# A change to a kernel

A Trainium2 kernel in raw Bass for eight cores. Each change is traced through the code before it is run; then its result is given, and at the end why.

## The inputs

From the reference program:

~~~python
D_MODEL = 1024
BATCH = 1
SEQ = 2048
DEPTH = 2
CHUNK = 64
Q_BLOCK = 128
N_A_LAYERS = DEPTH // 2
N_B_LAYERS = DEPTH - N_A_LAYERS
A_HEADS = 8
A_NOPE = 128
A_ROPE = 64
A_VDIM = 128
A_QK = A_NOPE + A_ROPE
A_Q_LORA = 384
A_KV_LORA = 256
A_WIDTH = A_HEADS * A_VDIM
A_IN = A_Q_LORA + A_KV_LORA + A_ROPE + A_WIDTH
ROPE_THETA = 10000.0
B_Q_HEADS = 16
B_KV_HEADS = 2
B_GROUP = B_Q_HEADS // B_KV_HEADS
B_HEAD_DIM = 64
B_WIDTH = B_Q_HEADS * B_HEAD_DIM
B_KV_WIDTH = B_KV_HEADS * B_HEAD_DIM
WINDOW = 128
WIN_CHUNKS = WINDOW // CHUNK
NUM_BUCKETS = 32
MAX_DISTANCE = 128
DEEPNORM_ALPHA = (2 * DEPTH) ** 0.25
DEEPNORM_BETA = (8 * DEPTH) ** -0.25
NORM_EPS = 1e-5
MASK_VALUE = -1e30
kernel_name = "yoco_mla_swa_sink_deepnorm"
_drawn_inputs = setup_inputs
def setup_inputs(seed: int = 0) -> dict:
    key = jax.random.key(seed)
    ks = jax.random.split(key, 14)
    f32 = jnp.float32
    nrm = lambda k, shape, scale: jax.random.normal(k, shape, f32) * scale
    return {
        "x": nrm(ks[0], (BATCH, SEQ, D_MODEL), 1.0),
        "w_in_a": nrm(ks[1], (N_A_LAYERS, D_MODEL, A_IN), D_MODEL ** -0.5),
        "q_norm_a": 1.0 + nrm(ks[2], (N_A_LAYERS, A_Q_LORA), 0.02),
        "kv_norm_a": 1.0 + nrm(ks[3], (N_A_LAYERS, A_KV_LORA), 0.02),
        "w_uq_a": nrm(ks[4], (N_A_LAYERS, A_Q_LORA, A_HEADS * A_QK), A_Q_LORA ** -0.5),
        "w_ukv_a": nrm(ks[5], (N_A_LAYERS, A_KV_LORA, A_HEADS * (A_NOPE + A_VDIM)), A_KV_LORA ** -0.5),
        "w_o_a": nrm(ks[6], (N_A_LAYERS, A_WIDTH, D_MODEL), A_WIDTH ** -0.5 * DEEPNORM_BETA),
        "w_kv_shared": nrm(ks[7], (D_MODEL, 2 * B_KV_WIDTH), D_MODEL ** -0.5),
        "w_in_b": nrm(ks[8], (N_B_LAYERS, D_MODEL, 2 * B_WIDTH), D_MODEL ** -0.5),
        "sinks_b": nrm(ks[9], (N_B_LAYERS, B_Q_HEADS), 0.5),
        "w_o_b": nrm(ks[10], (N_B_LAYERS, B_WIDTH, D_MODEL), B_WIDTH ** -0.5 * DEEPNORM_BETA),
        "rel_bias_table": nrm(ks[11], (NUM_BUCKETS, B_Q_HEADS), 0.2),
        "ln_gain": 1.0 + nrm(ks[12], (DEPTH, D_MODEL), 0.02),
        "ln_bias": nrm(ks[13], (DEPTH, D_MODEL), 0.02),
    }
def setup_inputs(seed=0):
    import zlib
    import numpy as np
    out = dict(_drawn_inputs(seed))
    spreads = {}
    factors = {'w_in_a': 2.914,
     'q_norm_a': 8.0,
     'kv_norm_a': 8.0,
     'w_uq_a': 3.316,
     'w_ukv_a': 2.898,
     'w_o_a': 2.892,
     'sinks_b': 38.97,
     'rel_bias_table': 8.0}
    for name, (base, spread) in spreads.items():
        noise = np.random.default_rng([zlib.crc32(name.encode()), seed]).standard_normal(out[name].shape)
        drawn = base * np.exp(spread * noise) if base else spread * noise
        out[name] = __import__('jax').numpy.asarray(drawn.astype(out[name].dtype))
    for name, factor in factors.items():
        out[name] = (out[name] * factor).astype(out[name].dtype)
    return out
~~~

## The kernel

This version passes the check below. Parts that the changes do not touch are left out, as marked.

~~~python
import math
import numpy as np
import concourse.bass as bass
from concourse import mybir
F32 = mybir.dt.float32
F32R = mybir.dt.float32r
ALU = mybir.AluOpType
ACT = mybir.ActivationFunctionType
AX = mybir.AxisListType
P = 128
D = 1024
S = 2048
NCORES = 8
KD = D // P
CH = 512
# ... lines 16 to 20 left out
Q_LORA, KV_LORA, ROPE, NOPE, VD, HA = 384, 256, 64, 128, 128, 8
QT, KT = Q_LORA // P, KV_LORA // P
HALF = ROPE // 2
GATE0 = Q_LORA + KV_LORA + ROPE
SCALE = float(NOPE + ROPE) ** -0.5
OWN = S // NCORES
BLOCKS = OWN // P + 1
NQ = BLOCKS * P
FIRST = S // P - BLOCKS
# ... lines 30 to 32 left out
HB, BD, GROUPS, BUCKETS = 16, 64, 2, 32
BAND = 2 * P
LINE = 3 * P
PAIRS = HB // 2
LEAD = KD
XR = 12
OR = 3
NOWN = QT + KD
# ... lines 41 to 46 stand in the diff
    if count > 0:
        eng.wait_ge(sem, count)
def product(nc, out, wh, wl, ah, al, first, last):
    nc.tensor.matmul(out, wh, ah, start=first, stop=False)
    nc.tensor.matmul(out, wh, al, start=False, stop=False)
    return nc.tensor.matmul(out, wl, ah, start=False, stop=last)
def attention_steps():
# ... lines 54 to 61 left out
    def behind(h, i, work):
# ... lines 63 to 70 left out
        for n in range(max(len(work), len(softmax))):
            last = softmax[n // every:n // every + 1] if (n + 1) % every == 0 else []
# ... lines 73 to 89 left out
def build(nc, x_t, x_rows_in, w_kv_a, w_own, gains, key_turn_in, key_table_in, key_mask_in, query_mask_in, w_u, w_up, w_ring, w_kv,
# ... lines 91 to 93 left out
    def at(name, where, shape, dt=F32):
        return nc.alloc_sbuf_tensor_at(name, shape, dt, offset=BASE + int(where * KB))
# ... lines 96 to 119 left out
    small = lambda name, n, shape: at(name, 220 + n / 32, shape)
# ... lines 121 to 146 left out
    w_raw, w_lo = ([at(f"w_{x}{s}", a, [P, D], dt) for s, (a, _) in enumerate(ring)] for x, dt in (("raw", F32), ("lo", F32R)))
    w_hi = [at(f"w_hi{s}", a, [P, D], F32R) for s, (_, a) in enumerate(ring)]
    g_hi, g_lo = (at(f"gated_{x}", a, [P, HA, NQ], F32R) for x, a in (("hi", 158), ("lo", 170)))
    kvw_raw, kvw_lo = (at(x, 137, [P, 2, KD, P], dt) for x, dt in (("kvw_raw", F32), ("kvw_lo", F32R)))
    kvw_hi = at("kvw_hi", 64, [P, 2, KD, P], F32R)
    x_own = at("x_own", 72, [P, BLOCKS, D])
# ... lines 153 to 160 stand in the diff
    affine_a = at("affine_a", 206, [P, 2, D])
    sink = at("sink", 214, [P, HB])
    swa_query_mask = at("swa_query_mask", 215, [P, OWN])
    one_hot = at("one_hot", 216, [BUCKETS, LINE])
    rel_tab = at("rel_tab", 217.5, [BUCKETS, HB])
# ... lines 166 to 178 stand in the diff
    sems = lambda name, n: [sem(f"{name}{i}") for i in range(n)]
    WP = KD
    wkv_loaded, wkv_hi_done, wkv_split = sems("wkv_loaded", WP), sem("wkv_hi_done"), sem("wkv_split")
    x_loaded, x_hi_done, x_split, x_used = sems("x_loaded", XR), sem("x_hi_done"), sem("x_split"), sem("x_used")
    own_loaded, own_hi_done, own_split, own_done = sems("own_loaded", OR), sem("own_hi_done"), sem("own_split"), sem("own_done")
    own_read = sem("own_read")
    consts_in, gain_in, table_in, consts_set = sem("consts_in"), sem("gain_in"), sem("table_in"), sem("consts_set")
    mask_in, mask_done, key_mask_done = sem("mask_in"), sem("mask_done"), sem("key_mask_done")
    kv_read, sq_done, sq_split, ssq_done = sem("kv_read"), sem("sq_done"), sem("sq_split"), sem("ssq_done")
    sq_added, sq_hi_done = sem("sq_added"), sem("sq_hi_done")
# ... lines 189 to 191 left out
    rms_done, rinv_k, c_done, c_hi, ckv_split = sem("rms_done"), sem("rinv_k"), sem("c_done"), sem("c_hi"), sem("ckv_split")
    rms_q_done, rinv_q, cq_done, cq_hi_done, cq_split = (
        sem(x) for x in ("rms_q_done", "rinv_q", "cq_done", "cq_hi_done", "cq_split"))
    rk_low, rk_parts, rk_sum, rk_hi, kr_split = (sem(x) for x in ("rk_low", "rk_parts", "rk_sum", "rk_hi", "kr_split"))
# ... lines 196 to 206 left out
    LATE_BLOCK = HA * BLOCKS - 2
# ... lines 208 to 210 left out
    u_loaded, up_loaded, u_hi_done, up_hi_done, u_split, up_split = (
        sem(x) for x in ("u_loaded", "up_loaded", "u_hi_done", "up_hi_done", "u_split", "up_split"))
    work_done, work_hi, work_free = sem("work_done"), sem("work_hi"), sem("work_free")
    score_done, max_done, top_done, neg_done = sem("score_done"), sem("max_done"), sem("top_done"), sem("neg_done")
    exp_done, sum_done, rinv_done, norm_done = sem("exp_done"), sem("sum_done"), sem("rinv_done"), sem("norm_done")
    rq_parts, rq_sum, rq_hi, rq_split = sem("rq_parts"), sem("rq_sum"), sem("rq_hi"), sem("rq_split")
    pv_done, gated_done, zeroed = sem("pv_done"), sem("gated_done"), sem("zeroed")
    w_loaded, w_hi_done, w_split, w_used = sems("w_loaded", WR), sem("w_hi_done"), sem("w_split"), sem("w_used")
    def w_ready(eng, m):
        eng.wait_ge(w_split, m + 1)
    HIGH_FILL = [("w", 1, 0), ("w", 1, 1), ("w", 2, 0), ("w", 2, 1), ("g", 0), ("w", 3, 0), ("w", 3, 1), ("g", 1), ("w", 4, 0),
                 ("w", 4, 1), ("g", 2), ("g", 3), ("g", 4), ("g", 5)]
    LOW_FILL = [(), (), ("w", 1, 0), ("w", 1, 1), ("w", 2, 0), ("w", 2, 1), ("g", 0), ("w", 3, 0), ("w", 3, 1), ("g", 1),
# ... lines 224 to 230 stand in the diff
    x_own_in, affine_in, affine_b_in, tail_in = sems("x_own_in", BLOCKS), sem("affine_in"), sem("affine_b_in"), sem("tail_in")
    half_done, half_added = sem("half_done"), sem("half_added")
    stat_done, mean_done, std_done, rstd_done = sem("stat_done"), sem("mean_done"), sem("std_done"), sem("rstd_done")
    centred, row_done, pool_row_scaled, pool_row_done, out_stored = (
        sem(x) for x in ("centred", "row_done", "pool_row_scaled", "pool_row_done", "out_stored"))
    x_turned, x_turn_hi, x_turn_split = sem("x_turned"), sem("x_turn_hi"), sem("x_turn_split")
    kv_done, k_hi_done, k_done, v_copied, v_turned, v_hi_done, v_done = (
        sem(x) for x in ("kv_done", "k_hi_done", "k_done", "v_copied", "v_turned", "v_hi_done", "v_done"))
    tile_done, gate_b_done, qb_hi_done, qb_split, qmask_done = (
# ... lines 240 to 246 stand in the diff
    last_exp = score_no(HA - 1, BLOCKS - 1, NCH - 1) + 1
    all_pv = HA * KBS
    with nc.Block() as block:
        @block.sync
        def _(sp):
            def load_x(j):
                need(sp, x_used, j - XR + 1)
                sp.dma_start(x_raw[:, j % XR, :], x_t[j]).then_inc(x_loaded[j % XR], 16)
            def load_own(o):
                need(sp, own_done, o - OR + 1)
                sp.dma_start(own_raw[:, o % OR, :, :], w_own[o]).then_inc(own_loaded[o % OR], 16)
            for p in range(WP):
                k = slice(p, p + 1)
# ... lines 260 to 293 left out
            def load_w(m):
                before = m - WR
# ... lines 296 to 321 left out
            for seq, t in enumerate(ORDER):
                sp.dma_start(x_own[:, seq, :], x_rows_in[t]).then_inc(x_own_in[seq], 16)
                if seq == 0:
                    for n, src in enumerate((ln_gain[0], ln_bias[0])):
                        sp.dma_start(affine_a[:, n, :], src.partition_broadcast(P)).then_inc(affine_in, 16)
            sp.wait_ge(g_split, HA)
            sp.dma_start(swa_key_mask[BD:, :], swa_key_mask_in).then_inc(tail_in, 16)
            for n, src in enumerate((ln_gain[1], ln_bias[1])):
                sp.dma_start(affine_b[:, n, :], src.partition_broadcast(P)).then_inc(affine_b_in, 16)
            bands = bass.AP(tensor=line.tensor, offset=P - 1, ap=[[LINE - 1, P], [P * LINE, HB], [1, BAND]])
            def load_bias(n):
                need(sp, swa_max, 4 * (n - 1))
                sp.dma_start(bias[:, n % 2, :, :], bands[:, 2 * n:2 * n + 2, :]).then_inc(bias_in[n % 2], 16)
            for m in range(WR, 2 * KD):
                load_w(m)
            sp.wait_ge(half_done, 2 * BLOCKS)
# ... lines 338 to 347 stand in the diff
                sp.wait_ge(row_done, BLOCKS + n + 1)
                cols = slice(n * CH, (n + 1) * CH)
                sp.dma_start(out[P:, cols], y_rows[:, 2, cols]).then_inc(out_stored, 16)
            sp.wait_ge(out_stored, 48)
        @block.gpsimd
        def _(pool):
# ... lines 354 to 357 left out
            def rotate_key(c):
# ... lines 359 to 362 left out
                pool.tensor_tensor(both, both, key_turn[:, c, :], ALU.mult).then_inc(rk_parts, 1)
# ... lines 364 to 366 left out
            def key_low(c):
                keys = slice(c * CH, (c + 1) * CH)
# ... lines 369 to 391 left out
            def rotate_queries(p):
# ... lines 393 to 399 left out
                for n in range(4):
                    to, from_ = (slice(x * HALF, (x + 1) * HALF) for x in (n, n ^ 1))
                    pool.tensor_tensor(swapped[to], raw[from_], sin[from_], ALU.mult).then_inc(rq_parts, 1)
                    pool.wait_ge(rq_parts, 5 * p + n + 1)
                pool.tensor_tensor(rotated, raw, cos, ALU.mult).then_inc(rq_parts, 1)
                pool.wait_ge(rq_parts, 5 * p + 5)
                pool.tensor_tensor(rotated, rotated, swapped, ALU.add).then_inc(rq_sum, 1)
# ... lines 407 to 410 left out
            for h in range(HA):
                if h + 1 < HA:
                    split_u(h + 1)
                for i in range(BLOCKS):
                    normalise(h, i)
                    if i == 0 and h % 2 == 1 and h + 1 < HA:
# ... lines 417 to 436 stand in the diff
            pool.wait_ge(centred, BLOCKS + 1)
            y = y_rows[:, 1, :]
            pool.tensor_scalar(y, y, rstd[:, BLOCKS % 2, 1:2], 1.0, ALU.mult, ALU.mult).then_inc(pool_row_scaled, 1)
            pool.wait_ge(pool_row_scaled, 1)
            pool.tensor_tensor(y, y, affine_b[:, 1, :], ALU.add).then_inc(pool_row_done, 1)
        @block.tensor
        def _(pe):
# ... lines 444 to 454 left out
            for c in range(NCH):
                need(pe, kv_read, c - 1)
                need(pe, c_done, (c - 1) * KT)
                for k in range(KD):
# ... lines 459 to 461 left out
                    for n in range(KT):
                        cols = slice(n * P, (n + 1) * P)
# ... lines 464 to 467 left out
                    last = nc.tensor.matmul(o, w_rope[:, k, :], x_lo[:, j % XR, :], start=False, stop=k == KD - 1)
# ... lines 469 to 472 left out
            for o in range(NOWN):
# ... lines 474 to 477 left out
                else:
                    before = max(p for p in range(o) if own_bank(p) is own_bank(o))
# ... lines 480 to 483 left out
                for k in range(KD):
                    s = ((NCH - 1) * KD + k) % XR
                    last = product(nc, own_bank(o)[:, 0:NQ], own_hi[:, o % OR, k, :], own_lo[:, o % OR, k, :],
# ... lines 487 to 498 left out
            for st in STEPS:
                if st[0] == "QN" or st[0] == "QR":
# ... lines 501 to 509 left out
                    for j in range(QT):
                        cols = slice(c0 + j * P, c0 + (j + 1) * P)
                        last = product(nc, out_[:, 0:NQ], hi[:, cols], lo[:, cols], cq_hi[:, j, :], cq_lo[:, j, :],
# ... lines 513 to 525 left out
                elif st[0] == "V":
# ... lines 527 to 529 left out
                    for half in range(2):
                        keys = slice((2 * jj + half) * P, (2 * jj + half + 1) * P)
                        o = out_[:, half * 2 * VD:(half + 1) * 2 * VD]
                        for j in range(KT):
                            cols = slice(j * 2 * VD, (j + 1) * 2 * VD)
                            last = product(nc, o, ckv_hi[:, j, keys], ckv_lo[:, j, keys], up_hi[:, cols], up_lo[:, cols],
                                           j == 0, j == KT - 1)
                    last.then_inc(work_done, 1)
                elif st[0] == "S":
# ... lines 539 to 553 left out
                    keys, rows = slice(kb * CH, kb * CH + width(i, kb)), slice(i * P, (i + 1) * P)
# ... lines 555 to 560 left out
                elif st[0] == "T":
# ... lines 562 to 567 left out
                    for i in range(i0, BLOCKS):
                        last = nc.tensor.transpose(out_[:, i * P:(i + 1) * P],
# ... lines 570 to 590 left out
            def turn_rows(seq, t):
                pe.wait_ge(row_done, seq + 1)
                for b in range(2):
                    need(pe, x_turn_split, 2 * seq + b - 1)
                    for j in range(4):
                        k = b * 4 + j
                        last = nc.tensor.transpose(bank[4 + b][:, j * P:(j + 1) * P], y_rows[:, t, k * P:(k + 1) * P], ident[:, :])
                    last.then_inc(x_turned, 1)
            rows = lambda t: slice(t * P, (t + 1) * P)
            for seq, t in enumerate(ORDER):
                if seq == 0:
                    pe.wait_ge(exp_done, last_exp)
                need(pe, half_added, 2 * (seq - 1))
                s = 2 * (seq % 2)
                for k in range(KD):
# ... lines 606 to 608 left out
                    for n in range(2):
                        cols = slice(n * CH, (n + 1) * CH)
                        last = product(nc, bank[s + n][:, :], g_hi[:, k, rows(t)], g_lo[:, k, rows(t)],
                                       w_hi[slot(k)][:, cols], w_lo[slot(k)][:, cols], k == 0, k == KD - 1)
                        if k == KD - 1:
                            last.then_inc(half_done, 1)
                    if seq == BLOCKS - 1 and k < KD - 1:
                        last.then_inc(w_used, 1)
                    if seq == BLOCKS - 1 and k == 5:
# ... lines 618 to 642 stand in the diff
                                       k == 0, k == KD - 1)
                    last.then_inc(kv_done, 1)
            def turn_values():
                pe.wait_ge(v_copied, 1)
# ... lines 647 to 660 stand in the diff
                if n == 0:
                    pe.wait_ge(k_done, GROUPS)
                    pe.wait_ge(half_added, 2 * BLOCKS)
                    pe.wait_ge(qmask_done, 4)
                need(pe, swa_max, 4 * n)
                for a in range(2):
# ... lines 667 to 674 stand in the diff
                for b in range(2):
                    need(pe, swa_turn_split, 2 * (n - 1) + b + 1)
                    if n == 0:
                        pe.wait_ge(x_turn_split, 6)
                    for j in range(4):
                        key, row, a = TILES[4 * b + j]
                        at_ = (key - row) * P
                        last = nc.tensor.transpose(bank[4 + b][:, j * P:(j + 1) * P], prob_b[:, n % 2, 2 * a + row, at_:at_ + P],
                                                   ident[:, :])
                    last.then_inc(swa_turned, 1)
            def swa_values(n):
                kv = n // (PAIRS // GROUPS)
                pe.wait_ge(swa_turn_split, 2 * n + 2)
                if n == 0:
                    pe.wait_ge(v_done, 1)
                    pe.wait_ge(k_done, GROUPS)
                need(pe, swa_gated, 2 * (n - 1))
                out_ = bank[6 + n % 2]
                for key, t0, t1, o0 in ((1, 2, 6, 0), (0, 0, 2, 0), (2, 6, 8, 2 * P)):
                    hi, lo = (x[:, n % 2, t0:t1, :].rearrange("p a n -> p (a n)") for x in (ptb_hi, ptb_lo))
                    o = out_[:, o0:o0 + (t1 - t0) * P]
                    for x, (a, b) in enumerate(((vs_hi, hi), (vs_hi, lo), (vs_lo, hi))):
                        last = nc.tensor.matmul(o, a[:, key, kv, :], b, start=key == 1 and x == 0, stop=key == 2 and x == 2,
                                                skip_group_check=True)
                last.then_inc(swa_pv, 1)
            def output_b(t, n, k0, k1):
                for k in range(k0, k1):
# ... lines 702 to 704 left out
                    cols = slice(n * CH, (n + 1) * CH)
                    last = product(nc, bank[2 * (1 - t) + n][:, :], gb_hi[:, k, rows(t)], gb_lo[:, k, rows(t)],
                                   w_hi[slot(m)][:, cols], w_lo[slot(m)][:, cols], k == 0, k == KD - 1)
                if k1 == KD:
                    last.then_inc(half_done, 1)
            for n in range(PAIRS + 5):
# ... lines 711 to 718 stand in the diff
                    output_b(0, 1, 0, 3)
                    output_b(0, 0, 2, 3)
                elif n == PAIRS + 2:
                    output_b(0, 0, 3, 4)
                    output_b(0, 1, 3, 4)
                    pe.wait_ge(swa_max, 4 * PAIRS)
                    output_b(1, 0, 0, 3)
                elif n == PAIRS + 3:
# ... lines 727 to 745 left out
        def _(act):
            copy = lambda out_, in_: nc.scalar.activation(out_, in_, ACT.Copy)
# ... lines 748 to 763 left out
            def key_swap(c):
                act.wait_ge(kv_read, c + 1)
                for n in range(2):
                    to = slice(ROPE + n * HALF, ROPE + (n + 1) * HALF)
# ... lines 768 to 772 left out
            def key_high(c):
                keys = slice(c * CH, (c + 1) * CH)
# ... lines 775 to 783 left out
            def kv_high(c):
                keys = slice(c * CH, (c + 1) * CH)
# ... lines 786 to 861 left out
            def w_high(m):
                act.wait_ge(w_loaded[slot(m)], 16 * (m // WR + 1))
                copy(w_hi[slot(m)][:, :], w_raw[slot(m)][:, :]).then_inc(w_hi_done, 1)
            def w_high_half(m, half):
# ... lines 866 to 868 left out
                cols = slice(half * CH, (half + 1) * CH)
                last = copy(w_hi[slot(m)][:, cols], w_raw[slot(m)][:, cols])
# ... lines 871 to 876 left out
            for st in STEPS:
# ... lines 878 to 899 left out
                elif st[0] == "E":
# ... lines 901 to 905 left out
                    nc.scalar.activation(prob_of(b, kb * CH, kb * CH + width(i, kb)), bank[kb][:, 0:width(i, kb)], ACT.Exp,
                                         bias=nmax[:, b % 2:b % 2 + 1], scale=SCALE,
# ... lines 908 to 925 left out
            def root(row):
                act.wait_ge(mean_done, row + 1)
                nc.scalar.activation(rstd[:, row % 2, 0:1], mv[:, 1:2], ACT.Sqrt, bias=eps[:, 0:1], scale=1.0).then_inc(std_done, 1)
            def turn_high(seq, t):
                for b in range(2):
                    act.wait_ge(x_turned, 2 * seq + b + 1)
                    copy(xt_hi[:, b * 4:(b + 1) * 4, t * P:(t + 1) * P],
                         bank[4 + b][:, :].rearrange("p (a n) -> p a n", a=4)).then_inc(x_turn_hi, 1)
            root(0)
            act.wait_ge(kvw_loaded, 16)
            copy(kvw_hi[:, :, :, :], kvw_raw[:, :, :, :]).then_inc(kvw_hi_done, 1)
            w_high(KD)
            turn_high(0, ORDER[0])
            root(1)
            for m in range(KD + 1, KD + 4):
                w_high(m)
            turn_high(1, ORDER[1])
# ... lines 943 to 1001 stand in the diff
                    need(act, swa_pv, n - 1)
                    copy(ptb_hi[:, n % 2, 4 * b:4 * b + 4, :].rearrange("p a n -> p (a n)"), bank[4 + b][:, :]).then_inc(swa_turn_hi, 1)
            def gated_high(n):
# ... lines 1005 to 1011 stand in the diff
                if n - 6 in LATE:
# ... lines 1013 to 1024 stand in the diff
        @block.vector
        def _(dve):
            tt = nc.vector.tensor_tensor
            def low(dst, src, hi):
                return tt(dst, src, r(hi), ALU.subtract)
            def wkv_low(p):
                k = slice(p, p + 1)
                dve.wait_ge(wkv_hi_done, 2 * p + 2)
                low(w_rope[:, k, ROPE:], wkv_raw[:, k, LAT:], w_rope[:, k, 0:ROPE]).then_inc(wkv_split, 1)
                low(wkv_lo[:, k, 0:LAT], wkv_raw[:, k, 0:LAT], wkv_hi[:, k, :]).then_inc(wkv_split, 1)
            def x_low(j):
                dve.wait_ge(x_hi_done, j + 1)
                low(x_lo[:, j % XR, :], x_raw[:, j % XR, :], x_hi[:, j % XR, :]).then_inc(x_split, 1)
            def own_low(o):
                dve.wait_ge(own_hi_done, o + 1)
                low(own_lo[:, o % OR, :, :], own_raw[:, o % OR, :, :], own_hi[:, o % OR, :, :]).then_inc(own_split, 1)
# ... lines 1041 to 1065 left out
            def kv_low(c):
                keys = slice(c * CH, (c + 1) * CH)
# ... lines 1068 to 1115 left out
            def w_low(m):
                dve.wait_ge(w_hi_done, m + 1)
                low(w_lo[slot(m)][:, :], w_raw[slot(m)][:, :], w_hi[slot(m)][:, :]).then_inc(w_split, 1)
# ... lines 1119 to 1190 left out
            def add_half(row, t, x, bank0, n):
                y, cols = y_rows[:, t, :], slice(n * CH, (n + 1) * CH)
# ... lines 1193 to 1219 left out
            def turn_low(seq, t):
                for b in range(2):
                    dve.wait_ge(x_turn_hi, 2 * seq + b + 1)
                    to = (slice(None), slice(b * 4, (b + 1) * 4), slice(t * P, (t + 1) * P))
                    low(xt_lo[to], bank[4 + b][:, :].rearrange("p (a n) -> p a n", a=4), xt_hi[to]).then_inc(x_turn_split, 1)
            dve.wait_ge(affine_in, 32)
            for seq, t in enumerate(ORDER):
                dve.wait_ge(x_own_in[seq], 16)
                layer_norm(seq, t, x_own[:, seq, :], 2 * (seq % 2), affine_a)
                if seq == 0:
                    w_low(KD)
                if seq == 1:
                    w_low(KD + 1)
                if seq < 2:
                    turn_low(seq, t)
                if seq == 1:
                    w_low(KD + 2)
                    w_low(KD + 3)
                    dve.wait_ge(kvw_hi_done, 1)
                    low(kvw_lo[:, :, :, :], kvw_raw[:, :, :, :], kvw_hi[:, :, :, :]).then_inc(kvw_split, 1)
# ... lines 1240 to 1263 stand in the diff
                    dve.wait_ge(tail_in, 64)
                for u in range(4):
# ... lines 1266 to 1282 stand in the diff
                    hi, lo = (x[:, n % 2, 4 * b:4 * b + 4, :].rearrange("p a n -> p (a n)") for x in (ptb_hi, ptb_lo))
# ... lines 1284 to 1289 stand in the diff
                    g = gate_b[part, n, :].rearrange("p (b n) -> p b n", b=2)
                    tt(g, src, g, ALU.mult).then_inc(swa_gated, 1)
# ... lines 1292 to 1298 stand in the diff
                if 6 <= n < PAIRS + 3:
                    gating(n - 6)
                if 4 <= n < PAIRS + 4:
                    swa_turn_low(n - 4)
                if n - 6 in LATE:
                    gated_low(n - 6)
                if 1 <= n <= PAIRS:
# ... lines 1306 to 1313 stand in the diff
            dve.wait_ge(affine_b_in, 32)
            first, second = BLOCKS, BLOCKS + 1
            for n in range(2):
                add_half(first, 1, y_rows[:, 1, :], 2, n)
            centre(first, 1, affine_b)
# ... lines 1319 to 1323 left out
            for n in range(2):
                scaled(second, 2, affine_b, slice(n * CH, (n + 1) * CH))
def rope_constants():
    power = -np.arange(HALF, dtype=np.float32) / np.float32(HALF)
    inv = (10000.0 ** power.astype(np.float64)).astype(np.float32)
    angle = inv[:, None] * np.arange(S, dtype=np.float32)[None, :]
    c, s = np.cos(angle), np.sin(angle)
# ... lines 1331 to 1360 left out
def tiles(w):
    return w.reshape(KD, P, -1, P).transpose(2, 1, 0, 3)
def kernel(**inputs):
    import concourse.bacc as bacc
    from concourse.bass_utils import run_bass_kernel_spmd
    nc = bacc.Bacc("TRN2", target_bir_lowering=False, num_devices=1, dynamic_dma_scratch_size=1024)
    a = {k: np.asarray(v) for k, v in inputs.items()}
    x, w_in = a["x"][0], a["w_in_a"][0]
    uq = a["w_uq_a"][0].reshape(QT, P, HA, NOPE + ROPE).transpose(2, 1, 0, 3)
    uqr = uq[..., NOPE:].reshape(HA // 2, 2, P, QT, ROPE).transpose(0, 2, 3, 1, 4).reshape(HA // 2, P, -1)
# ... lines 1371 to 1378 stand in the diff
        "gains": np.concatenate([a["kv_norm_a"][0], a["q_norm_a"][0]]).reshape(KT + QT, P).T,
        "w_u": np.concatenate([uq[..., :NOPE].reshape(HA, P, -1), ukv[..., :NOPE].reshape(HA, P, -1)], -1),
        "w_up": np.concatenate([uv, uqr], -1), "w_ring": w_ring,
        "w_kv": tiles(a["w_kv_shared"]).transpose(1, 0, 2, 3), "ln_gain": a["ln_gain"], "ln_bias": a["ln_bias"],
        "sinks": a["sinks_b"][0], "rel_table": a["rel_bias_table"], "onehot": bucket_constants(),
        "ident": np.eye(P, dtype=np.float32),
    }
    same = {k: np.ascontiguousarray(v) for k, v in same.items()}
    table = rope_constants()
    turn = np.concatenate([table[:, 0], table[HALF:, 1], table[:HALF, 1]])
    maps = []
    for core in range(NCORES):
        shift = S - (core + 1) * OWN
        rotated = np.roll(x, shift, axis=0)
        km, qm, ks, qs = mask_constants(core)
        own = {
            "x_t": rotated.reshape(NCH, CH, KD, P).transpose(0, 2, 3, 1).reshape(NCH * KD, P, CH),
# ... lines 1396 to 1406 left out
~~~

## The check

Each version is built for the chip and then run in the instruction-level simulator with its race detector on. The run must end, and the outputs must be finite and agree with the reference within bounds. A version can fail by a data race, a semaphore race, a deadlock, NaN or inf, wrong values, a read of memory that it has not written, or a refusal by the build. The simulator fills memory that was never written with NaN and refuses most reads of bytes that still belong to an earlier tile.

## Change 1, to the kernel above

~~~diff
--- before.py
+++ after.py
@@ -41,6 +41,9 @@
 WARM = 10
 WR = 9
 NW = 4 * KD
+TILE_ORDER = [("g", 0), ("g", 1), ("g", 2), ("g", 3), ("q", 0), ("q", 1), ("q", 2), ("g", 4), ("q", 3), ("g", 5), ("q", 4), ("g", 6),
+              ("q", 5), ("q", 6), ("g", 7), ("q", 7)]
+FILLS = {2: 4, 3: 5, 4: 6, 6: 7}
 def r(ap):
     return ap.bitcast(F32)
 def need(eng, sem, count):
@@ -153,8 +156,8 @@
     y_rows = at("y_rows", 84, [P, BLOCKS, D])
     affine_b = at("affine_b", 96, [P, 2, D])
     xt_hi, xt_lo = (at(f"xt_{x}", a, [P, KD, NQ], F32R) for x, a in (("hi", 104), ("lo", 116)))
-    k_st = at("k_st", 128, [P, GROUPS, NQ], F32R)
-    k_hm = at("k_hm", 131, [P, GROUPS, NQ], F32R)
+    k_hh = at("k_hh", 128, [P, GROUPS, NQ], F32R)
+    k_lm = at("k_lm", 131, [P, GROUPS, NQ], F32R)
     vs_hi, vs_lo = (at(f"vs_{x}", a, [P, BLOCKS, GROUPS, P], F32R) for x, a in (("hi", 146), ("lo", 149)))
     v_turn = at("v_turn", 152, [P, NQ])
     swa_key_mask = at("swa_key_mask", 153.5, [P, NQ])
@@ -166,13 +169,11 @@
     line_sb = at("line_sb", 218, [HB, LINE])
     gate_b = at("gate_b", 72, [P, PAIRS, OWN])
     gb_hi, gb_lo = (at(f"gated_b_{x}", a, [P, PAIRS, OWN], F32R) for x, a in (("hi", 137), ("lo", 174)))
-    prob_b = at("prob_b", 64, [P, 2, 4, BAND])
+    prob_b = at("prob_b", 182, [P, 2, 4, BAND + 2])
     bias = at("bias", 158, [P, 2, 2, BAND])
     ptb_hi, ptb_lo = (at(f"ptb_{x}", a, [P, 2, 8, P], F32R) for x, a in (("hi", 162), ("lo", 206)))
-    qb_hh = at("qb_hh", 80, [P, 2, 2, OWN], F32R)
-    qb_lm = at("qb_lm", 170, [P, 2, 2, OWN], F32R)
-    mxb, nmaxb, sumb, rinvb, esink, den = (small(x, 12 + n, [P, 2, 4]) for n, x in
-                                          enumerate(("mxb", "nmaxb", "sumb", "rinvb", "esink", "den")))
+    qb = [at(f"qb{s}", a, [P, 2, 2, OWN], F32R) for s, a in enumerate((80, 170))]
+    mxb, nmaxb, sumb, rinvb = (small(x, 12 + n, [P, 2, 4]) for n, x in enumerate(("mxb", "nmaxb", "sumb", "rinvb")))
     bank = [nc.alloc_psum_tensor(f"bank{i}", [P, CH], F32) for i in range(8)]
     line = nc.dram_tensor("bias_line", [HB, P, LINE], F32).ap()
     sem = lambda name: nc.alloc_semaphore(name)
@@ -224,7 +225,12 @@
                 ("w", 4, 0), ("w", 4, 1), ("g", 2), ("g", 3), ("g", 4), ("g", 5)]
     EARLY = 5
     LATE = range(PAIRS - 3, PAIRS)
-    tile_bank = lambda n: bank[(2, 3, 6, 7)[n] if n < 4 else 2 + n % 2]
+    place = {t: i for i, t in enumerate(TILE_ORDER)}
+    def tile_out(i):
+        if i < 2:
+            return bank[6 + i][:, 0:OWN]
+        half = (i - 2) // 2 % 2
+        return bank[2 + i % 2][:, half * OWN:(half + 1) * OWN]
     slot = lambda m: (m + 8) % WR
     g_hi_done, g_split = sem("g_hi_done"), sem("g_split")
     kvw_loaded, kvw_hi_done, kvw_split = sem("kvw_loaded"), sem("kvw_hi_done"), sem("kvw_split")
@@ -240,7 +246,7 @@
         sem(x) for x in ("tile_done", "gate_b_done", "qb_hi_done", "qb_split", "qmask_done"))
     line_made, line_copied, line_stored, bias_in = sem("line_made"), sem("line_copied"), sem("line_stored"), sems("bias_in", 2)
     swa_scored, swa_max, swa_neg, swa_exp, swa_sink = (sem(x) for x in ("swa_scored", "swa_max", "swa_neg", "swa_exp", "swa_sink"))
-    swa_den, swa_rinv, swa_norm = sem("swa_den"), sem("swa_rinv"), sem("swa_norm")
+    gates_done, swa_rinv, swa_norm = sem("gates_done"), sem("swa_rinv"), sem("swa_norm")
     swa_turned, swa_turn_hi, swa_turn_split = sem("swa_turned"), sem("swa_turn_hi"), sem("swa_turn_split")
     swa_pv, swa_gated, gb_hi_done, gb_split = sem("swa_pv"), sem("swa_gated"), sem("gb_hi_done"), sem("gb_split")
     ORDER = (1, 2, 0)
@@ -338,10 +344,11 @@
             sp.wait_ge(line_stored, 16)
             load_bias(0)
             load_bias(1)
+            BIAS_BEHIND = {23: (2,), 26: (3,), 28: (4,), 29: (5,), 31: (6, 7)}
             for m in range(2 * KD, NW):
                 load_w(m)
-                if m >= 3 * KD + 2:
-                    load_bias(m - 3 * KD)
+                for n in BIAS_BEHIND.get(m, ()):
+                    load_bias(n)
             sp.wait_ge(pool_row_done, 1)
             sp.dma_start(out[0:P, :], y_rows[:, 1, :]).then_inc(out_stored, 16)
             for n in range(2):
@@ -417,20 +424,30 @@
                         rotate_queries((h + 1) // 2)
                 if h % 2 == 0 and h + 2 < HA:
                     split_up(h // 2 + 1)
+            def sink_column(n):
+                need(pool, swa_exp, 4 * (n - 1))
+                to = prob_b[:, n % 2, :, BAND:BAND + 1].rearrange("p (a b) n -> p a (b n)", a=2)
+                pool.tensor_copy(to, sink[:, 2 * n:2 * n + 2].unsqueeze(2).broadcast_to([P, 2, 2])).then_inc(swa_sink, 1)
             def swa_normalise(n):
                 pool.wait_ge(swa_rinv, n + 1)
                 for u in range(4):
-                    tile = prob_b[:, n % 2, u, :]
+                    tile = prob_b[:, n % 2, u, 0:BAND]
                     pool.tensor_scalar(tile, tile, rinvb[:, n % 2, u:u + 1], 1.0, ALU.mult, ALU.mult).then_inc(swa_norm, 1)
             def gated_split(n):
                 pool.wait_ge(swa_gated, 2 * n + 2)
                 pool.tensor_copy(gb_hi[:, n, :], gate_b[:, n, :]).then_inc(gb_hi_done, 1)
                 pool.wait_ge(gb_hi_done, n + 1)
                 pool.tensor_tensor(gb_lo[:, n, :], gate_b[:, n, :], r(gb_hi[:, n, :]), ALU.subtract).then_inc(gb_split, 1)
+            pool.wait_ge(tail_in, 64)
+            pool.wait_ge(swa_scored, 2)
+            for n in range(2):
+                sink_column(n)
             for n in range(PAIRS):
                 if n >= 4:
                     gated_split(n - 4)
                 swa_normalise(n)
+                if n + 2 < PAIRS:
+                    sink_column(n + 2)
             gated_split(PAIRS - 4)
             pool.wait_ge(affine_b_in, 32)
             pool.wait_ge(rstd_done, BLOCKS + 1)
@@ -618,25 +635,29 @@
                         turn_rows(1, ORDER[1])
                 if seq == 1:
                     turn_rows(0, ORDER[0])
-            def tile(n):
-                m = KD + n
-                if n == 0:
+            def tile(*of):
+                i = place[of]
+                m = KD + i
+                if i == 0:
                     pe.wait_ge(x_turn_split, 4)
+                elif i == 2:
                     pe.wait_ge(half_added, 4)
-                elif n >= 4:
-                    before = max(p for p in range(n) if tile_bank(p) is tile_bank(n))
-                    pe.wait_ge(gate_b_done, min(before + 1, KD))
-                    if before >= KD:
-                        pe.wait_ge(qb_split, 2 * (before + 1 - KD))
+                elif i >= 6:
+                    kind, before = TILE_ORDER[i - 4]
+                    if kind == "g":
+                        pe.wait_ge(gate_b_done, before + 1)
+                    else:
+                        pe.wait_ge(qb_split, 2 * before + 2)
                 w_ready(pe, m)
                 for k in range(KD):
                     cols = slice(k * P, (k + 1) * P)
-                    last = product(nc, tile_bank(n)[:, 0:OWN], w_hi[slot(m)][:, cols], w_lo[slot(m)][:, cols],
+                    last = product(nc, tile_out(i), w_hi[slot(m)][:, cols], w_lo[slot(m)][:, cols],
                                    xt_hi[:, k, P:], xt_lo[:, k, P:], k == 0, k == KD - 1)
                 last.then_inc(tile_done, 1)
             def keys_and_values():
                 pe.wait_ge(x_turn_split, 6)
                 pe.wait_ge(kvw_split, 1)
+                pe.wait_ge(gate_b_done, 2)
                 for j, out_ in ((1, bank[7]), (0, bank[6])):
                     for k in range(KD):
                         last = product(nc, out_[:, 0:NQ], kvw_hi[:, j, k, :], kvw_lo[:, j, k, :], xt_hi[:, k, :], xt_lo[:, k, :],
@@ -647,14 +668,11 @@
                 for j in range(BLOCKS):
                     last = nc.tensor.transpose(bank[7][:, j * P:(j + 1) * P], v_turn[:, j * P:(j + 1) * P], ident[:, :])
                 last.then_inc(v_turned, 1)
-            for n in range(KD):
-                tile(n)
-                if n == 4:
+            for n in range(4):
+                tile("g", n)
+                if n == 2:
                     turn_rows(2, ORDER[2])
-                if n == 6:
-                    keys_and_values()
-                if n == 7:
-                    turn_values()
+            keys_and_values()
             def swa_scores(n):
                 kv = n // (PAIRS // GROUPS)
                 pe.wait_ge(qb_split, 2 * n + 2)
@@ -667,8 +685,8 @@
                     for b in range(2):
                         o = bank[a][:, b * BAND:(b + 1) * BAND]
                         q, keys = slice(b * P, (b + 1) * P), slice(b * P, b * P + BAND)
-                        nc.tensor.matmul(o, qb_hh[:, n % 2, a, q], k_st[:, kv, keys], start=True, stop=False)
-                        nc.tensor.matmul(o, qb_lm[:, n % 2, a, q], k_hm[:, kv, keys], start=False, stop=True).then_inc(swa_scored, 1)
+                        nc.tensor.matmul(o, qb[n % 2][:, a, 0, q], k_hh[:, kv, keys], start=True, stop=False)
+                        nc.tensor.matmul(o, qb[n % 2][:, a, 1, q], k_lm[:, kv, keys], start=False, stop=True).then_inc(swa_scored, 1)
             TILES = [(0, 0, 0), (0, 0, 1), (1, 0, 0), (1, 0, 1), (1, 1, 0), (1, 1, 1), (2, 1, 0), (2, 1, 1)]
             def swa_turn(n):
                 pe.wait_ge(swa_norm, 4 * n + 4)
@@ -711,8 +729,13 @@
                 if 2 <= n < PAIRS + 2:
                     swa_scores(n - 2)
                 if n < PAIRS:
-                    tile(KD + n)
+                    tile("q", n)
+                    if n in FILLS:
+                        tile("g", FILLS[n])
+                    if n == 0:
+                        turn_values()
                 elif n == PAIRS:
+                    pe.wait_ge(gate_b_done, KD)
                     output_b(0, 0, 0, 2)
                 elif n == PAIRS + 1:
                     pe.wait_ge(qb_split, 2 * PAIRS)
@@ -943,59 +966,60 @@
             root(2)
             nc.scalar.preload_act_table_set("silu_and_others")
             def gate_tile(n):
-                act.wait_ge(tile_done, n + 1)
-                nc.scalar.activation(gate_b[:, n, :], tile_bank(n)[:, 0:OWN], ACT.Silu).then_inc(gate_b_done, 1)
-            GATE_TURNS = [(12, 13), (14, 15), (16, 17), (18,), (19,), (20,), (21,), (22,)]
-            for n in range(KD):
-                if n == 0:
-                    act.wait_ge(half_added, 4)
-                gate_tile(n)
-                for m in GATE_TURNS[n]:
-                    w_high(m)
-                if n == 4:
-                    turn_high(2, ORDER[2])
-                if n == 6:
-                    act.wait_ge(kv_done, 1)
-                    copy(v_turn[:, :], bank[7][:, 0:NQ]).then_inc(v_copied, 1)
-                    act.wait_ge(kv_done, 2)
-                    for kv in range(GROUPS):
-                        src = bank[6][kv * BD:(kv + 1) * BD, 0:NQ]
-                        copy(k_st[0:BD, kv, :], src).then_inc(k_hi_done, 1)
-                        copy(k_hm[0:BD, kv, :], src).then_inc(k_hi_done, 1)
-                        if kv == 0:
-                            act.wait_ge(tail_in, 80)
-                        copy(k_hm[BD:, kv, :], swa_key_mask[BD:, :]).then_inc(k_hi_done, 1)
-                if n == 7:
-                    act.wait_ge(v_turned, 1)
-                    for kv in range(GROUPS):
-                        for twice in range(2):
-                            copy(vs_hi[:, :, kv, twice * BD:(twice + 1) * BD],
-                                 bank[7][:, 0:NQ].rearrange("p (a n) -> p a n", a=BLOCKS)[:, :, kv * BD:(kv + 1) * BD])\
-                                .then_inc(v_hi_done, 1)
-            nc.scalar.preload_act_table_set("exp_and_others")
+                act.wait_ge(tile_done, place["g", n] + 1)
+                nc.scalar.activation(gate_b[:, n, :], tile_out(place["g", n]), ACT.Silu if n < 4 else ACT.Copy).then_inc(gate_b_done, 1)
+            def late_gates():
+                act.wait_ge(gate_b_done, KD)
+                nc.scalar.activation(gate_b[:, 4:, :], gate_b[:, 4:, :], ACT.Silu).then_inc(gates_done, 1)
+            act.wait_ge(half_added, 4)
+            gate_tile(0)
+            w_high(12)
+            w_high(13)
+            gate_tile(1)
             act.wait_ge(half_done, 2 * BLOCKS)
+            act.wait_ge(half_added, 2 * BLOCKS)
             for s in range(2):
                 for a in range(2):
-                    copy(qb_lm[BD:, s, a, :], swa_query_mask[BD:, :]).then_inc(qmask_done, 1)
+                    copy(qb[s][BD:, a, 1, :], swa_query_mask[BD:, :]).then_inc(qmask_done, 1)
+            w_high(14)
+            w_high(15)
+            gate_tile(2)
+            turn_high(2, ORDER[2])
+            w_high(16)
+            w_high(17)
+            gate_tile(3)
+            nc.scalar.preload_act_table_set("exp_and_others")
+            act.wait_ge(tail_in, 80)
+            for kv in range(GROUPS):
+                copy(k_lm[BD:, kv, :], swa_key_mask[BD:, :]).then_inc(k_hi_done, 1)
+            w_high(18)
+            act.wait_ge(kv_done, 1)
+            copy(v_turn[:, :], bank[7][:, 0:NQ]).then_inc(v_copied, 1)
+            act.wait_ge(kv_done, 2)
+            for kv in range(GROUPS):
+                src = bank[6][kv * BD:(kv + 1) * BD, 0:NQ]
+                for twice in range(2):
+                    copy(k_hh[twice * BD:(twice + 1) * BD, kv, :], src).then_inc(k_hi_done, 1)
+            def values_high():
+                act.wait_ge(v_turned, 1)
+                for kv in range(GROUPS):
+                    for twice in range(2):
+                        copy(vs_hi[:, :, kv, twice * BD:(twice + 1) * BD],
+                             bank[7][:, 0:NQ].rearrange("p (a n) -> p a n", a=BLOCKS)[:, :, kv * BD:(kv + 1) * BD])\
+                            .then_inc(v_hi_done, 1)
             def query_high(n):
-                act.wait_ge(tile_done, KD + n + 1)
-                if n == 0:
-                    act.wait_ge(half_added, 2 * BLOCKS)
+                act.wait_ge(tile_done, place["q", n] + 1)
                 need(act, swa_scored, 4 * (n - 1))
                 for a in range(2):
-                    src = bank[2 + n % 2][a * BD:(a + 1) * BD, 0:OWN]
-                    for twice in range(2):
-                        nc.scalar.activation(qb_hh[twice * BD:(twice + 1) * BD, n % 2, a, :], src, ACT.Copy, scale=BD ** -0.5)\
-                            .then_inc(qb_hi_done, 1)
+                    src = tile_out(place["q", n])[a * BD:(a + 1) * BD].unsqueeze(1).broadcast_to([BD, 2, OWN])
+                    nc.scalar.activation(qb[n % 2][0:BD, a, :, :], src, ACT.Copy, scale=BD ** -0.5).then_inc(qb_hi_done, 1)
             def swa_softmax(n):
                 act.wait_ge(swa_neg, n + 1)
+                act.wait_ge(swa_sink, n + 1)
                 for u in range(4):
-                    p = prob_b[:, n % 2, u, :]
+                    p = prob_b[:, n % 2, u, 0:BAND + 1]
                     nc.scalar.activation(p, p, ACT.Exp, bias=nmaxb[:, n % 2, u:u + 1], scale=1.0,
                                          accum_out=sumb[:, n % 2, u:u + 1]).then_inc(swa_exp, 1)
-                for a in range(2):
-                    nc.scalar.activation(esink[:, n % 2, 2 * a:2 * a + 2], nmaxb[:, n % 2, 2 * a:2 * a + 2], ACT.Exp,
-                                         bias=sink[:, 2 * n + a:2 * n + a + 1], scale=1.0).then_inc(swa_sink, 1)
             def swa_turn_high(n):
                 for b in range(2):
                     act.wait_ge(swa_turned, 2 * n + b + 1)
@@ -1005,7 +1029,7 @@
                 act.wait_ge(swa_gated, 2 * n + 2)
                 act.wait_ge(gb_split, n)
                 copy(gb_hi[:, n, :], gate_b[:, n, :]).then_inc(gb_hi_done, 1)
-            TURNS = {3: 23, 4: 24, 5: 25, 6: 26, 7: 27, 8: 28, 9: 29, 10: 30, 11: 31}
+            TURNS = {n: n + 19 for n in range(13)}
             for n in range(PAIRS + 5):
                 if 4 <= n < PAIRS + 4:
                     swa_turn_high(n - 4)
@@ -1013,12 +1037,18 @@
                     gated_high(n - 6)
                 if 1 <= n <= PAIRS:
                     query_high(n - 1)
+                if n - 1 in FILLS:
+                    gate_tile(FILLS[n - 1])
                 if 2 <= n < PAIRS + 2:
                     swa_softmax(n - 2)
-                if n in TURNS:
-                    w_high(TURNS[n])
                 if n == PAIRS + 1:
+                    nc.scalar.preload_act_table_set("silu_and_others")
+                if n == PAIRS + 2:
+                    late_gates()
                     nc.scalar.preload_act_table_set("sqrt_and_others")
+                w_high(TURNS[n])
+                if n == 1:
+                    values_high()
             gated_high(PAIRS - 1)
             for t in range(2):
                 root(BLOCKS + t)
@@ -1240,24 +1270,25 @@
             for n in range(4, KD):
                 w_low(KD + n)
             turn_low(2, ORDER[2])
-            for m in range(2 * KD, 2 * KD + 4):
+            for m in range(2 * KD, 2 * KD + 3):
                 w_low(m)
             dve.wait_ge(k_hi_done, 3 * GROUPS)
             for kv in range(GROUPS):
-                low(k_st[BD:, kv, :], bank[6][kv * BD:(kv + 1) * BD, 0:NQ], k_st[0:BD, kv, :]).then_inc(k_done, 1)
-            dve.wait_ge(v_hi_done, 4)
-            for kv in range(GROUPS):
-                for twice in range(2):
-                    to = (slice(None), slice(None), kv, slice(twice * BD, (twice + 1) * BD))
-                    last = low(vs_lo[to], bank[7][:, 0:NQ].rearrange("p (a n) -> p a n", a=BLOCKS)[:, :, kv * BD:(kv + 1) * BD],
-                               vs_hi[to])
-            last.then_inc(v_done, 1)
+                low(k_lm[0:BD, kv, :], bank[6][kv * BD:(kv + 1) * BD, 0:NQ], k_hh[0:BD, kv, :]).then_inc(k_done, 1)
+            def values_low():
+                dve.wait_ge(v_hi_done, 4)
+                for kv in range(GROUPS):
+                    for twice in range(2):
+                        to = (slice(None), slice(None), kv, slice(twice * BD, (twice + 1) * BD))
+                        last = low(vs_lo[to], bank[7][:, 0:NQ].rearrange("p (a n) -> p a n", a=BLOCKS)[:, :, kv * BD:(kv + 1) * BD],
+                                   vs_hi[to])
+                last.then_inc(v_done, 1)
             def query_low(n):
-                dve.wait_ge(qb_hi_done, 4 * n + 4)
+                dve.wait_ge(qb_hi_done, 2 * n + 2)
                 for a in range(2):
-                    src = bank[2 + n % 2][a * BD:(a + 1) * BD, 0:OWN]
-                    nc.vector.scalar_tensor_tensor(out=qb_lm[0:BD, n % 2, a, :], in0=src, scalar=BD ** -0.5,
-                                                   in1=r(qb_hh[0:BD, n % 2, a, :]), op0=ALU.mult, op1=ALU.subtract).then_inc(qb_split, 1)
+                    src = tile_out(place["q", n])[a * BD:(a + 1) * BD]
+                    nc.vector.scalar_tensor_tensor(out=qb[n % 2][BD:, a, 0, :], in0=src, scalar=BD ** -0.5,
+                                                   in1=r(qb[n % 2][0:BD, a, 0, :]), op0=ALU.mult, op1=ALU.subtract).then_inc(qb_split, 1)
             def swa_maxima(n):
                 dve.wait_ge(bias_in[n % 2], 16 * (n // 2 + 1))
                 if n == 0:
@@ -1266,17 +1297,15 @@
                     a, b = u // 2, u % 2
                     dve.wait_ge(swa_scored, 4 * n + 2 * a + 2)
                     need(dve, swa_turned, 2 * (n - 1))
-                    nc.vector.tensor_tensor_reduce(prob_b[:, n % 2, u, :], bank[a][:, b * BAND:(b + 1) * BAND], bias[:, n % 2, a, :],
+                    nc.vector.tensor_tensor_reduce(prob_b[:, n % 2, u, 0:BAND], bank[a][:, b * BAND:(b + 1) * BAND], bias[:, n % 2, a, :],
                                                    1.0, sink[:, 2 * n + a:2 * n + a + 1], ALU.add, ALU.max,
                                                    mxb[:, n % 2, u:u + 1]).then_inc(swa_max, 1)
                 dve.wait_ge(swa_max, 4 * n + 4)
                 nc.vector.tensor_scalar(nmaxb[:, n % 2, :], mxb[:, n % 2, :], -1.0, None, ALU.mult).then_inc(swa_neg, 1)
             def swa_inverse(n):
                 dve.wait_ge(swa_exp, 4 * n + 4)
-                dve.wait_ge(swa_sink, 2 * n + 2)
-                tt(den[:, n % 2, :], sumb[:, n % 2, :], esink[:, n % 2, :], ALU.add).then_inc(swa_den, 1)
-                dve.wait_ge(swa_den, n + 1)
-                nc.vector.reciprocal(rinvb[:, n % 2, :], den[:, n % 2, :]).then_inc(swa_rinv, 1)
+                need(dve, swa_norm, 4 * (n - 1))
+                nc.vector.reciprocal(rinvb[:, n % 2, :], sumb[:, n % 2, :]).then_inc(swa_rinv, 1)
             def swa_turn_low(n):
                 for b in range(2):
                     dve.wait_ge(swa_turn_hi, 2 * n + b + 1)
@@ -1284,6 +1313,8 @@
                     low(lo, bank[4 + b][:, :], hi).then_inc(swa_turn_split, 1)
             def gating(n):
                 dve.wait_ge(swa_pv, n + 1)
+                if n == 4:
+                    dve.wait_ge(gates_done, 1)
                 for a in range(2):
                     part = slice(a * BD, (a + 1) * BD)
                     src = bank[6 + n % 2][part, :].rearrange("p (b a n) -> p b a n", b=2, a=2)[:, :, a, :]
@@ -1292,7 +1323,7 @@
             def gated_low(n):
                 dve.wait_ge(gb_hi_done, n + 1)
                 low(gb_lo[:, n, :], gate_b[:, n, :], gb_hi[:, n, :]).then_inc(gb_split, 1)
-            LOWS = {0: 20, 1: 21, 2: 22, 3: 23, 4: 24, 5: 25, 6: 26, 7: 27, 8: 28, 9: 29, 10: 30, 11: 31}
+            LOWS = {n: n + 19 for n in range(13)}
             for n in range(PAIRS + 5):
                 if 2 <= n < PAIRS + 2:
                     swa_maxima(n - 2)
@@ -1306,8 +1337,9 @@
                     query_low(n - 1)
                 if 2 <= n < PAIRS + 2:
                     swa_inverse(n - 2)
-                if n in LOWS:
-                    w_low(LOWS[n])
+                w_low(LOWS[n])
+                if n == 1:
+                    values_low()
                 if n >= PAIRS + 2:
                     gating(n - 5)
             gated_low(PAIRS - 1)
@@ -1371,8 +1403,9 @@
     ukv = a["w_ukv_a"][0].reshape(KT, P, HA, NOPE + VD).transpose(2, 1, 0, 3)
     uv = ukv[..., NOPE:].reshape(HA // 2, 2, P, KT, VD).transpose(0, 2, 3, 1, 4).reshape(HA // 2, P, -1)
     w_in_b = a["w_in_b"][0]
-    w_ring = np.concatenate([a["w_o_a"][0].reshape(KD, P, D), tiles(w_in_b[:, D:]).reshape(KD, P, D),
-                             tiles(w_in_b[:, :D]).reshape(KD, P, D), a["w_o_b"][0].reshape(KD, P, D)])
+    tiles_b = {"g": tiles(w_in_b[:, D:]).reshape(KD, P, D), "q": tiles(w_in_b[:, :D]).reshape(KD, P, D)}
+    w_ring = np.concatenate([a["w_o_a"][0].reshape(KD, P, D), np.stack([tiles_b[kind][n] for kind, n in TILE_ORDER]),
+                             a["w_o_b"][0].reshape(KD, P, D)])
     same = {
         "w_kv_a": w_in[:, Q_LORA:GATE0].reshape(KD, P, -1).transpose(1, 0, 2),
         "w_own": tiles(np.concatenate([w_in[:, :Q_LORA], w_in[:, GATE0:]], 1)),
~~~

### Trace

1. The diff, hunk by hunk.
- `TILE_ORDER` and `FILLS` interleave gate and query tiles.
- `k_st`/`k_hm` become `k_hh`/`k_lm` at 128 and 131.
- `prob_b` moves from 64 to 182 and gains two columns. `qb_hh`/`qb_lm` become `qb[0]` at 80 and `qb[1]` at 170. `esink` and `den` go.
- `tile_bank` becomes `tile_out`: banks 6, 7, then halves of banks 2 and 3.
- `swa_den` goes and `gates_done` comes.
- SP: `BIAS_BEHIND`.
- Pool: `sink_column`, waiting on `tail_in` 64 and `swa_scored` 2.
- PE: tile waits, `keys_and_values`, scores operands and tile placement.
- ACT: gates, masks, keys, queries, softmax over 257 columns, `late_gates`, `TURNS`.
- DVE: key, value and query lows, `swa_inverse`, a gate wait, `LOWS`.
- Host: `w_ring` is stacked in the new order.

2. Weight order. PE calls g0..g3, q0, q1, q2+g4, q3+g5, q4+g6, q5, q6+g7, q7. `TILE_ORDER` gives the same list, so m runs 8..23 in issue order, and the host stacks by that list. The `tile_done` waits use `place[...] + 1`: g4 waits for 8 and q7 for 16. These agree.

3. Score algebra. The first product gives q_hi·k_hi from rows 0..63 and q_lo·k_hi from rows 64..127, since `k_hh` repeats the high keys. The second gives q_hi·k_lo and the mask product. All wanted terms are present. `k_hi_done` receives two mask copies and four key copies, which is `3 * GROUPS` = 6. `qb_hi_done` is now two per pair, matching `2 * n + 2`. The query low takes one PSUM and one SBUF tensor, within the Trainium skill's PSUM limit for VectorE.

4. Memory for the queries. `qb` is 2·2·256·4 = 4096 bytes: 80..84 and 170..174. The first lies over `x_own` row block 2, last read by the half additions; `act.wait_ge(half_added, 2 * BLOCKS)` closes that. The second lies over `g_lo`, and `half_done` 6 closes it.

5. `prob_b` is 2·4·258·4 = 8256 bytes, from 182 to about 190.06. `gb_lo` and `g_lo` end at 182. The owners of 182..190.06, including the ring offsets, are left out, so nothing is concluded.

6. Sink softmax. `sink_column(n)` writes column 256 of the four tiles with the sink of head a = u // 2. The maximum starts from the same sink, so every exponent is at most zero, and the accumulator includes the sink term. Can a column be overwritten too soon? Trip 2 needs `swa_exp` 4, the exponentials of pair 0. Can `sumb` be overwritten before the reciprocal? ACT waits `swa_sink` 3, which Pool raises after `swa_rinv` 1. `rinvb` is guarded by `need(dve, swa_norm, 4 * (n - 1))`. All close.

7. Does SP's bias placement deadlock? After load 23, bias 2 waits for `swa_max` 4, from PE and DVE trip 2; load 23 needs slot 14's tile, also PE trip 2. Bias 3 follows load 26, whose old tile is 17 on trip 3, and waits `swa_max` 8. Bias 6 and 7 follow load 31, old tile 22 on trip 6, and wait for 20 and 24 on trips 6 and 7; they are used on trips 8 and 9. DVE splits 19 on trip 0 and 31 on trip 12, always after those loads can be issued. No cycle among the printed waits.

8. Late gates. All eight gate tiles raise `gate_b_done` to 8 by ACT trip 7. ACT applies Silu to 4..7 on trip 10, and DVE's `gating(4)` on trip 10 waits `gates_done`. ACT's earlier work in trip 10 needs PE's transposes for pair 6, whose DVE dependency was met on trip 9. No cycle.

9. Banks 6 and 7. g0 and g1 go there after `x_turn_split` 4, raised by DVE after its layer-A work. `keys_and_values` waits `gate_b_done` 2. The value transposes wait `v_copied`, and `swa_values` waits `v_done` and `k_done`. These close.

10. Banks 2 and 3 by half. For i = 2..7 the places are: g2 bank 2 half 0, g3 bank 3 half 0, q0 bank 2 half 1, q1 bank 3 half 1, q2 bank 2 half 0, g4 bank 3 half 0. The wait for i ≥ 6 names only `TILE_ORDER[i - 4]`, the former tenant of the same half. A `start=True` in one half clears the bank's bits but not the other half's finished data, so values survive. The access rule is the concern: by the Trainium skill's PSUM page, a TensorE write and a ScalarE or VectorE read of the same bank × quadrant collide even at disjoint columns.

11. Does another wait order the other half's readers? For q0 against g2's read: `keys_and_values` waits `x_turn_split` 6, behind `turn_high(2, ...)`, behind `gate_tile(2)`; closed. For q1 against g3's read: `turn_values` waits `v_copied`, behind `gate_tile(3)`; closed. For q2 against q0's readers: `swa_scores(0)` waits `qb_split` 2; closed.

12. For g4 against q1's readers. PE after q1 runs `swa_scores(0)` (`qb_split` 2), q2 (`gate_b_done` 3), then g4, which waits `gate_b_done` 4 and `w_ready` 15. DVE raises that `w_split` before its loop. Nothing waits for `qb_split` 4, which comes only in `swa_scores(1)` and in g5. ACT reads q1 on trip 2 after `tile_done` 6, behind `w_high(20)` and `values_high()`; DVE reads it after that. So PE may write bank 3 columns 0..255 while ACT or DVE reads bank 3 columns 256..511, on all partitions. g5 against q2's readers has the same shape: g5 is in bank 3 and q2 in bank 2, so that pair is clear. But g5 (bank 3 half 1) waits only for `qb_split` 4, while g4's ACT read of bank 3 half 0 has no wait until g6. That is a second unordered pair.

13. `swa_query_mask` is now copied before ACT's `tail_in` 80 wait, where it used to follow it. The loads and any earlier ACT or PE wait on `tail_in` are left out. Pool's 64 wait has a similar doubt, since the key-mask DMA also raises that semaphore; `swa_scored` 2 follows ACT's 80 through `k_done`, so the sink bytes themselves are ordered. Neither is decided here.

14. Weighing. Values, counts and progress hold. The strongest printed fault is the half-bank sharing: g4 in bank 3 against the reads of q1, then g5 against the read of g4. It is a same-bank conflict with no ordering, although the bytes are disjoint, so a byte-only detector would let it through. The mask read is a lesser possibility of the same class. The forecast is a data race in the form of a PSUM bank conflict, with passing a serious alternative.

Verdict before the run: it fails with a data race (chance of passing: 45 in 100).

### Result

The version failed with a data race.

~~~text
PsumBankConflict: PSUM bank conflict (core 0): PE WRITE(bank3) and the earlier Activation READ(bank3) both use PSUM bank 3, partitions 0-31, and nothing orders them: the earlier instruction is Activation instruction #501 and engine PE is only synchronized with Activation instructions through #495.
Prior Instruction I-6104 : ACT Activation wait:S[tile_done]>=6 out=[dt.float32r@qb1_178_set:[[1024, 64], [1, 512]]] in=[dt.float32@bank3_set+256:[[512, 64], [0, 2], [1, 256]], 0, 0.125, 0] func=ActivationFunctionType.Copy  update:S[qb_hi_done]++1
Current Instruction I-4513 :  PE Matmult wait:S[w_split]>=16 out=[dt.float32@bank3_set:[[512, 128], [1, 256]]] in=[dt.float32r@xt_hi_156_set+128:[[3072, 128], [1, 256]], dt.float32r@w_hi5_144_set:[[1024, 128], [1, 128]]] start_tensor_calc=True stop_tensor_calc=False tile_size=(128, 128) tile_position=(0, 0) 
~~~

## Trying a fix

Step 12 found it: PE I-4513, `w_split` 16, is g4 writing bank 3 from column 0; ACT I-6104, `tile_done` 6, reads q1 at +256. This repair orders bank neighbours; pairing each filler with its own trip's query avoids waiting on that trip's readers.

~~~diff
--- before.py
+++ after.py
@@ -227,9 +227,12 @@
     LATE = range(PAIRS - 3, PAIRS)
     place = {t: i for i, t in enumerate(TILE_ORDER)}
+    fill_trip = {g: n for n, g in FILLS.items()}
+    def tile_bank(kind, n):
+        return 2 + (fill_trip.get(n, n) if kind == "g" else n) % 2
     def tile_out(i):
         if i < 2:
             return bank[6 + i][:, 0:OWN]
-        half = (i - 2) // 2 % 2
-        return bank[2 + i % 2][:, half * OWN:(half + 1) * OWN]
+        half = int(TILE_ORDER[i][0] == "q")
+        return bank[tile_bank(*TILE_ORDER[i])][:, half * OWN:(half + 1) * OWN]
     slot = lambda m: (m + 8) % WR
     g_hi_done, g_split = sem("g_hi_done"), sem("g_split")
@@ -643,10 +646,8 @@
                 elif i == 2:
                     pe.wait_ge(half_added, 4)
-                elif i >= 6:
-                    kind, before = TILE_ORDER[i - 4]
-                    if kind == "g":
-                        pe.wait_ge(gate_b_done, before + 1)
-                    else:
-                        pe.wait_ge(qb_split, 2 * before + 2)
+                elif of[0] == "q":
+                    need(pe, qb_split, 2 * (of[1] - 1))
+                    before = max(g for kind, g in TILE_ORDER[2:i] if kind == "g" and tile_bank(kind, g) == tile_bank(*of))
+                    pe.wait_ge(gate_b_done, before + 1)
                 w_ready(pe, m)
                 for k in range(KD):
@@ -1036,8 +1037,8 @@
                 if n - 6 in LATE:
                     gated_high(n - 6)
+                if n - 1 in FILLS:
+                    gate_tile(FILLS[n - 1])
                 if 1 <= n <= PAIRS:
                     query_high(n - 1)
-                if n - 1 in FILLS:
-                    gate_tile(FILLS[n - 1])
                 if 2 <= n < PAIRS + 2:
                     swa_softmax(n - 2)
~~~

Each query now waits for all earlier readers of its bank. A filler follows its query into that bank; ACT reads the filler first, so both writes precede either read, and DVE follows `qb_hi_done`. The waits name work of earlier trips, so no cycle is expected, and weight order and tile counts stay. Left-out owners of `prob_b`'s bytes and later waits could still hide a second fault; passing is more likely than not. Chance of passing: 70 in 100.

The patched version passed the check.

The run confirms that the fault is gone and that no cycle or later fault fails the check; the patched version was not run on a chip. The patch cures it. ACT's read of a query now waits for its filler's tile and follows the filler's read, so that overlap is given up. The new `qb_split` wait repeats what `swa_scores` already waits for. No run tested the ACT swap alone.

## Why change 1 failed

By the PSUM page of the Trainium skill, two engines may not access one bank and quadrant at the same time, even at disjoint columns. Before the change each layer-B tile took columns 0 to 255 of its bank, and PE waited for the readers of the last tile in that bank. That wait covered the whole bank; `TILE_ORDER[i - 4]` covers one half.

By that page a chip would be harmed when the accesses overlap: an error status and wrong data are possible.

The trace in hindsight. Step 12 decided it. It has one slip: it says g5 against q2's readers has "the same shape", then clears it. One pair it missed is q3 (place 8, bank 2), which waits `qb_split` 2, and 4 through `swa_scores(1)`, while q2's readers end at 6. Step 9's "after its layer-A work" is false: `x_turn_split` 4 comes from `turn_low` at seq 1, before the third `layer_norm`. Two labels are loose: step 6's "Trip 2" is the call `sink_column(2)`, which Pool makes on its trip 0, and step 7's "slot 14" is weight tile 14, since `slot` counts modulo 9. Neither changes what those steps conclude. Step 12's second pair, g5 against g4's read, follows from the printed lines, though no run reported it; in the patched version g4 is in bank 2 and g5 in bank 3. Steps 5 and 13 rested on left-out lines; the patched version keeps the lines they doubt, so the check accepts them.

To carry over. When two engines' tiles are packed into halves of one PSUM bank, check each write against the other engines' accesses to the other half in the same 32-partition quadrants too: waiting for the same half's former tenant does not order the bank.
